# A change to a kernel

A Trainium2 kernel in Tile. Each change is traced through the code before it is run; then its result is given, and at the end why.

## The inputs

From the reference program:

~~~python
D_MODEL = 1024
BATCH = 1
SEQ = 2048
DEPTH = 1
MLSTM_HEADS = 4
MLSTM_HEAD_DIM = 128
MLSTM_WIDTH = MLSTM_HEADS * MLSTM_HEAD_DIM
MLSTM_CHUNK = 128
N_GATES = 4 * MLSTM_HEADS
MLA_HEADS = 4
QK_NOPE = 128
QK_ROPE = 64
V_HEAD = 128
Q_LORA = 256
KV_LORA = 128
MLA_WIDTH = MLA_HEADS * V_HEAD
Q_BLOCK = 128
ROPE_THETA = 10000.0
D_MIX = MLSTM_WIDTH + MLA_WIDTH
OFF_Q = 0
OFF_K = OFF_Q + MLSTM_WIDTH
OFF_V = OFF_K + MLSTM_WIDTH
OFF_O = OFF_V + MLSTM_WIDTH
OFF_G = OFF_O + MLSTM_WIDTH
OFF_CQ = OFF_G + N_GATES
OFF_CKV = OFF_CQ + Q_LORA
OFF_KR = OFF_CKV + KV_LORA
IN_COLS = OFF_KR + QK_ROPE
D_FF = 2816
CONV_WIDTH = 3
PLE_DIM = 256
EPS = 1e-6
kernel_name = 'hybrid_mlstm_mla_convffn_block'
_drawn_inputs = setup_inputs
def setup_inputs(seed: int = 0) -> dict:
    key = jax.random.key(seed)
    ks = jax.random.split(key, 24)
    f32 = jnp.float32
    def nrm(k, shape, scale):
        return jax.random.normal(k, shape, f32) * scale
    def gain(k, shape):
        return 1.0 + 0.02 * jax.random.normal(k, shape, f32)
    gate_i = nrm(ks[4], (DEPTH, 2, MLSTM_HEADS), 0.1)
    gate_f = jnp.linspace(3.0, 6.0, MLSTM_HEADS, dtype=f32) + nrm(ks[5], (DEPTH, 2, MLSTM_HEADS), 0.1)
    b_gates = jnp.stack([gate_i, gate_f], axis=2).reshape(DEPTH, N_GATES)
    return {
        'x': nrm(ks[0], (BATCH, SEQ, D_MODEL), 1.0),
        'p': nrm(ks[1], (DEPTH, BATCH, SEQ, PLE_DIM), 1.0),
        'ln_mix_g': gain(ks[2], (DEPTH, D_MODEL)),
        'w_in': nrm(ks[3], (DEPTH, D_MODEL, IN_COLS), D_MODEL ** -0.5),
        'b_gates': b_gates,
        'conv_qk_w': nrm(ks[6], (DEPTH, CONV_WIDTH, 2 * MLSTM_WIDTH), CONV_WIDTH ** -0.5),
        'conv_qk_b': nrm(ks[7], (DEPTH, 2 * MLSTM_WIDTH), 0.02),
        'mlstm_norm_g': gain(ks[8], (DEPTH, MLSTM_WIDTH)),
        'q_norm_g': gain(ks[9], (DEPTH, Q_LORA)),
        'w_uq': nrm(ks[10], (DEPTH, Q_LORA, MLA_HEADS * (QK_NOPE + QK_ROPE)), Q_LORA ** -0.5),
        'kv_norm_g': gain(ks[11], (DEPTH, KV_LORA)),
        'w_ukv': nrm(ks[12], (DEPTH, KV_LORA, MLA_HEADS * (QK_NOPE + V_HEAD)), KV_LORA ** -0.5),
        'w_out': nrm(ks[13], (DEPTH, D_MIX, D_MODEL), D_MIX ** -0.5),
        'ln_ffn_g': gain(ks[14], (DEPTH, D_MODEL)),
        'w_up': nrm(ks[15], (DEPTH, D_MODEL, 2 * D_FF), D_MODEL ** -0.5),
        'conv_ffn_w': nrm(ks[16], (DEPTH, CONV_WIDTH, 2 * D_FF), CONV_WIDTH ** -0.5),
        'conv_ffn_b': nrm(ks[17], (DEPTH, 2 * D_FF), 0.02),
        'w_down': nrm(ks[18], (DEPTH, D_FF, D_MODEL), D_FF ** -0.5),
        'ple_norm_g': gain(ks[19], (DEPTH, D_MODEL)),
        'w_ple_gate': nrm(ks[20], (DEPTH, D_MODEL, D_MODEL), D_MODEL ** -0.5),
        'w_ple_proj': nrm(ks[21], (DEPTH, PLE_DIM, D_MODEL), PLE_DIM ** -0.5),
        'ple_post_g': gain(ks[22], (DEPTH, D_MODEL)),
        'final_g': gain(ks[23], (D_MODEL,)),
    }
def setup_inputs(seed=0):
    import zlib
    import numpy as np
    out = dict(_drawn_inputs(seed))
    spreads = {}
    factors = {'ln_mix_g': 4.211,
     'conv_qk_b': 64.0,
     'mlstm_norm_g': 31.963,
     'q_norm_g': 8.0,
     'kv_norm_g': 8.0,
     'ln_ffn_g': 4.344,
     'conv_ffn_b': 4.432,
     'ple_norm_g': 64.0,
     'ple_post_g': 56.512,
     'final_g': 8.462}
    for name, (base, spread) in spreads.items():
        noise = np.random.default_rng([zlib.crc32(name.encode()), seed]).standard_normal(out[name].shape)
        drawn = base * np.exp(spread * noise) if base else spread * noise
        out[name] = __import__('jax').numpy.asarray(drawn.astype(out[name].dtype))
    for name, factor in factors.items():
        out[name] = (out[name] * factor).astype(out[name].dtype)
    return out
~~~

## The kernel

This version passes the check below. Parts that the changes do not touch are left out, as marked.

~~~python
from contextlib import ExitStack
import itertools
from itertools import chain
import concourse.bass as bass
import concourse.tile as tile
from concourse import mybir
from concourse.masks import make_identity
from concourse._compat import with_exitstack
F32 = mybir.dt.float32
F32R = mybir.dt.float32r
BF16 = mybir.dt.bfloat16
AF = mybir.ActivationFunctionType
# ... lines 13 to 16 left out
P = 128
S = 2048
D = 1024
KT = D // P
NT = S // P
NH = 4
# ... lines 23 to 32 left out
SB = 512
LAG_T, LAG_X, LAG_R = 1, 2, 2
# ... lines 35 to 37 left out
def pause(n):
    for _ in range(n):
        yield
def _f(ap):
    return ap.bitcast(F32)
def _rot(kind, idx):
    idx = list(idx)
    i = 0
    while True:
        yield f"{kind}{idx[i % len(idx)]}"
        i += 1
class Block:
    def __init__(self, ctx, tc, d):
# ... lines 51 to 53 left out
        self.pw = ctx.enter_context(tc.tile_pool(name="pw", bufs=1))
        self.cst = ctx.enter_context(tc.tile_pool(name="cst", bufs=1))
        self.sm1 = ctx.enter_context(tc.tile_pool(name="sm1", bufs=1))
        self.smp = ctx.enter_context(tc.tile_pool(name="smp", bufs=12))
        self.place = ctx.enter_context(tc.tile_pool(name="place", bufs=1))
# ... lines 59 to 65 left out
        self.qk_d = dt([NT, P, 8, P], F32, name="qk_d")
        self.v_d = dt([NT, P, 512], F32, name="v_d")
        self.o_d = dt([NT, P, 512], F32, name="o_d")
        self.rest_d = dt([P, 4, S], F32, name="rest_d")
# ... lines 70 to 72 left out
        self.wo_d = dt([NH, P, D], F32, name="wo_d")
        self.cb_d = dt([NT, P, NH, 129], F32, name="cb_d")
        self.kn_d = dt([NT, P, NH, P], F32, name="kn_d")
        self.row_d = dt([P, 2, P], F32, name="row_d")
        self.r_d = dt([S], F32, name="r_d")
        self.y_d = dt([NT, P, 8, P], F32, name="y_d")
        self.h1_d = dt([NT, P, D], F32, name="h1_d")
        self.x2_d = dt([P, KT, S], F32, name="x2_d")
        self.t_d = dt([2, 4, P, 4, 512], F32, name="t_d")
        self.s_d = dt([NC2, 2, P, D], F32, name="s_d")
        self.hid_d = dt([NC2, P, S], F32, name="hid_d")
        self.h2_d = dt([NT, P, D], F32, name="h2_d")
    def at(self, tag, shape, dt=F32, name=None):
        pool = {"x": self.px, "w": self.pw}.get(tag[0], self.place)
        return pool.tile(shape, dt, name=name or f"pl_{tag}", tag=tag)
# ... lines 88 to 116 left out
    def run(self, out):
        def pools(es, side, *names):
            for n, b in names:
                setattr(self, "p" + n, es.enter_context(self.tc.tile_pool(
                    name=n, bufs=b, space=PSUM, side=side, reuse_waits="tile")))
# ... lines 122 to 125 left out
        self.attend(chain(tail, self.mlstm()))
# ... lines 127 to 143 left out
    def in_proj(self):
# ... lines 145 to 147 left out
        wrot, rrot, trot, srot = _rot("w", range(9)), _rot("w", range(9, 13)), _rot("t", range(4)), _rot("s", range(3))
        w_in = d["w_in"][0].rearrange("(a b p) c -> a p b c", b=2, p=P)
        def load_w(c0, n, before=None):
            out, raws = [], []
            def load(k2):
                raw = self.at(next(rrot), [P, 2, 512], name="wraw")
                nc.sync.dma_start(raw[:, :, :n], w_in[k2, :, :, c0:c0 + n])
                raws.append(raw)
# ... lines 156 to 159 left out
            for k2 in range(KT // 2):
# ... lines 161 to 163 left out
                for b in range(2):
                    w = self.at(next(wrot), [P, 2, 512], F32R, "wsp")
                    self.split_g(raw[:, b, :n], gcol[:, 2 * k2 + b:2 * k2 + b + 1], w[:, 0, :n], w[:, 1, :n])
                    out.append(w)
            return out
        def nat(st, ws, n):
            ps = self.bank()
            c, o = st // 4, (st % 4) * P
            for kt in range(KT):
                f, k = divmod(kt, 4)
                self.mm3(ps[:, :n], xh[c][f][:, k, o:o + P], xl[c][f][:, k, o:o + P],
                         ws[kt][:, 0, :n], ws[kt][:, 1, :n], kt == 0, kt == KT - 1)
# ... lines 176 to 182 stand in the diff
            nc.scalar.activation(sq, x_t, AF.Square)
            ss = self.at("t7", [P, 4, P], name="x_ss")
            nc.vector.tensor_tensor(ss, sq[:, 0:4], sq[:, 4:8], op=ALU.add)
            nc.vector.tensor_tensor(ss[:, 0:2], ss[:, 0:2], ss[:, 2:4], op=ALU.add)
            ps = self.pml.tile([P, 4], F32, name="ssp", tag="ml")
            for i in range(2):
# ... lines 189 to 196 left out
        def rest(st):
# ... lines 198 to 204 left out
            sc = self.at(next(srot), [P, 6, 32], name="sc6")
            nc.sync.dma_start(sc[:, 0:2], d["rope"][st * P:(st + 1) * P])
            cos, sin, tt = sc[:, 0], sc[:, 1], sc[:, 2:6]
# ... lines 208 to 217 left out
            nc.vector.tensor_tensor(tt[:, 0, :], x1, cos, op=ALU.mult)
            nc.vector.tensor_tensor(tt[:, 1, :], x2, sin, op=ALU.mult)
            nc.vector.tensor_tensor(tt[:, 2, :], x2, cos, op=ALU.mult)
            nc.vector.tensor_tensor(tt[:, 3, :], x1, sin, op=ALU.mult)
            nc.vector.tensor_tensor(nn[:, 384:416], tt[:, 0, :], tt[:, 1, :], op=ALU.subtract)
            nc.vector.tensor_tensor(nn[:, 416:448], tt[:, 2, :], tt[:, 3, :], op=ALU.add)
            nc.vector.tensor_copy(nn[:, 448:512], nn[:, 384:448])
            return nn
        def turn_rest(st, nn):
            pt = self.ppv.tile([P, 4, P], F32, name="rtp", tag="pv")
            for j in range(4):
# ... lines 229 to 235 stand in the diff
        ones = self.cst.tile([P, 4], F32, name="ones")
        nc.vector.memset(ones, 1.0)
        nq, xq = {}, {}
        def turn_in(st):
            x_t = xq.pop(st)
            split_x(st, x_t)
# ... lines 242 to 245 left out
        for st in range(NT + LAG_X):
# ... lines 247 to 251 left out
                self.row_bcast(gn[:, 256:384], d["kv_norm_g"][0], 128)
                bg = self.row_bcast(self.cst.tile([P, 16], F32, name="bg"), d["b_gates"][0], 16)
            if 1 <= st < NT:
                turn_in(st)
            if 0 <= st - LAG_X < NT:
                nq[st - LAG_X] = rest(st - LAG_X)
# ... lines 258 to 263 stand in the diff
            if st < LAG_R:
                turn_rest(NT - LAG_R + st, nq.pop(NT - LAG_R + st))
# ... lines 266 to 271 stand in the diff
            ps = nat(st, ws, 512)
            t = self.at(next(trot), [P, 512], name="vo")
# ... lines 274 to 279 stand in the diff
        pc = self.tbank([P, 32])
        nc.tensor.transpose(pc, cw, self.ident[:32, :32])
# ... lines 282 to 288 stand in the diff
            nc.sync.dma_start(raw, d["w_in"][0, :, j * P:(j + 1) * P].rearrange("(k p) c -> p k c", p=P))
            out = []
            for f in range(2):
                w = self.at(next(wrot), [P, 4, 2, P], F32R, "wqk")
                for k in range(4):
                    kt = 4 * f + k
                    self.split_g(raw[:, kt], gcol[:, kt:kt + 1], w[:, k, 0], w[:, k, 1])
                out.append(w)
            return out
# ... lines 298 to 304 stand in the diff
        def block(j, c, bank):
            ws, h = wqk[j], c // 2
            if (j, h) not in us:
                u = us[j, h] = self.at(next(urot), [P, H + 2], name="u")
                e = h * (H + 1)
                nc.vector.memset(u[:, e:e + 1], 0.0)
            ps = bank()
            for kt in range(KT):
                f, k = divmod(kt, 4)
                self.mm3(ps, ws[f][:, k, 0], ws[f][:, k, 1], xh[c][f][:, k, :], xl[c][f][:, k, :],
                         kt == 0, kt == KT - 1)
                if kt % 2 and kt < KT - 1:
                    pump()
            o = (c % 2) * 512
            nc.vector.tensor_tensor(us[j, h][:, 1 + o:513 + o], ps, rrow[h][:, o:o + 512], op=ALU.mult)
            if c in (1, 2) and (j, 1 - h) in us:
                u = us[j, 0], us[j, 1]
                nc.vector.tensor_copy(u[1][:, 0:1], u[0][:, H:H + 1])
# ... lines 323 to 336 stand in the diff
            for j in range(6):
                wqk[j + 1] = load_qk(j + 1)
                for c in range(4):
                    block(j, c, self.bank)
                    if c:
                        conv(j, c - 1)
                conv(j, 3)
# ... lines 344 to 346 left out
            for _ in side:
                pass
# ... lines 349 to 351 left out
            conv(6, 3)
# ... lines 353 to 356 left out
            conv(6, 2)
            conv(7, 3)
            att = self.attend_begin()
            next(att)
            vals = [self.load_kv(2 + i, w) for i, w in enumerate(("w5", "w7"))]
            block(6, 0, self.bank)
            conv(6, 1)
# ... lines 364 to 378 stand in the diff
        self.ng = getattr(self, "ng", -1) + 1
        pool, tag = ((self.ptr, "tr"), (self.ppv, "pv"), (self.ptr, "tr"), (self.pml, "ml"))[self.ng % 4]
        return pool.tile(shape or [P, 512], F32, name=name, tag=tag)
    def load_kr(self):
        raws = []
        for c in range(2):
            raws.append(self.at(("w5", "w7")[c], [P, 1024], name="krr"))
            self.nc.sync.dma_start(raws[c], self.rest_d[:, 3, c * 1024:(c + 1) * 1024])
        return raws
    def split_kr(self, raws):
        self.kr2, self.krl = [self.at(f"x{14 + i}", [P, S], F32R, f"kr{i}") for i in range(2)]
        for c in range(4):
            sl = slice(c * 512, (c + 1) * 512)
            self.split(raws[c // 2][:, (c % 2) * 512:(c % 2) * 512 + 512], self.kr2[:, sl], self.krl[:, sl])
    def load_kv(self, i, place):
        raw = self.at(place, [P, 1024], name="kvr")
        hs = slice((i % 2) * 1024, (i % 2) * 1024 + 1024)
        self.nc.sync.dma_start(raw, self.vv_d.rearrange("p k c -> p (k c)")[:, hs] if i // 2 else self.rest_d[:, 2, hs])
        return raw
    def split_kv(self, raws, quarters):
        for i in quarters:
# ... lines 400 to 407 left out
            for e in range(2):
                sl = slice((i % 2) * 1024 + e * 512, (i % 2) * 1024 + e * 512 + 512)
                self.split(raws[i % 2][:, e * 512:e * 512 + 512], hi[:, sl], lo[:, sl])
    def absorb(self):
        nc, d = self.nc, self.d
        mm = nc.tensor.matmul
        uq = self.at("w3", [P, NH, 256], name="uqt")
        nc.sync.dma_start(uq, d["w_uq_turned"])
        uk, uv = [self.at(("t4", "t5")[i], [P, NH, P], name="ukvt") for i in range(2)]
        for i, t in enumerate((uk, uv)):
            nc.sync.dma_start(t, d["w_ukv_turned"][:, i])
        self.wqr = []
        for kt in range(2):
            r = self.at(("w13", "w4")[kt], [P, 768], name="wqr")
            nc.sync.dma_start(r, d["w_uq"][0, kt * P:(kt + 1) * P, :])
            self.wqr.append(r)
        def load(h):
            r = self.at("w8", [P, D], name="wor")
# ... lines 426 to 432 stand in the diff
                mm(ps[:, h], uq[:, h, kt * P:(kt + 1) * P], uk[:, h], start=True, stop=True)
            nc.scalar.copy(self.wqr[kt].rearrange("p (h c) -> p h c", h=NH)[:, :, 0:P], ps)
            yield
        for h in range(NH):
            wh, wl = [self.at(t, [P, D], F32R, "woa") for t in ("w5", "w7")]
            self.split(raw, wh, wl)
            if h + 1 < NH:
                raw = load(h + 1)
            us = self.at(f"s{h % 2}", [P, 2, P], F32R, "uvs")
            self.split(uv[:, h], us[:, 0], us[:, 1])
            yield from pause(2)
            for hf in range(2):
                fs = slice(hf * 512, hf * 512 + 512)
                ps = self.gbank()
# ... lines 447 to 453 stand in the diff
        wq = []
        for kt in range(2):
            w = [self.at(("w3", "w5", "w7", "w2")[2 * kt + i], [P, 768], F32R, "wq") for i in range(2)]
            self.split(self.wqr[kt], w[0], w[1])
            wq.append(w)
        rw = lambda kt, i: wq[kt][i].rearrange("p (h c) -> p h c", h=NH)[:, :, P:192]
        def load(c):
            raw = self.at("t4", [P, 2, 256], name="qraw")
            nc.sync.dma_start(raw, self.rest_d[:, 0:2, c * 256:(c + 1) * 256])
            return raw
        raw = load(0)
        for _ in range(3):
            yield
        for c in range(8):
            sl = slice(c * 256, (c + 1) * 256)
# ... lines 469 to 479 left out
            for t in range(2):
                ts = slice(t * P, (t + 1) * P)
                ps = self.gbank([P, NH, 64], "qpr")
                for kt in range(2):
                    self.mm3(ps, ch[:, kt, ts], cl[:, kt, ts], rw(kt, 0), rw(kt, 1), kt == 0, kt == 1)
# ... lines 485 to 487 left out
                tt = self.at("t5", [P, 4, NH, 32], name="qtt")
                ro = self.at("s2", [P, NH, 64], name="qro")
                sr = self.at("t6", [P, NH, P], name="qsr")
                nc.vector.tensor_tensor(tt[:, 0], x1, cos, op=ALU.mult)
                nc.vector.tensor_tensor(tt[:, 1], x2, sin, op=ALU.mult)
                nc.vector.tensor_tensor(tt[:, 2], x2, cos, op=ALU.mult)
                nc.vector.tensor_tensor(tt[:, 3], x1, sin, op=ALU.mult)
                nc.vector.tensor_tensor(ro[:, :, 0:32], tt[:, 0], tt[:, 1], op=ALU.subtract)
                nc.vector.tensor_tensor(ro[:, :, 32:64], tt[:, 2], tt[:, 3], op=ALU.add)
# ... lines 497 to 500 left out
                for i in range(2):
                    h = 2 * t + i
                    ws = slice(h * 192, h * 192 + P)
# ... lines 504 to 512 left out
                so = so2[:, t]
                nc.scalar.copy(so.bitcast(F32R), p2)
                nc.sync.dma_start(self.q_d[:, c, :, 1, ts].rearrange("h p t -> p h t"), so)
            nc.sync.dma_start(self.q_d[:, c, :, 0, :].rearrange("h p t -> p h t"), o)
    def gates(self):
        nc = self.nc
# ... lines 519 to 526 stand in the diff
        V = nc.vector
        pbank = lambda: self.pml.tile([P, P], F32, name="gps", tag="ml")
        def flip(dst, src):
            V.tensor_copy(dst[0:64], src[0:64])
            V.tensor_copy(dst[64:128], src[64:128, ::-1])
# ... lines 532 to 538 stand in the diff
            flip(o, pt)
            return o
        zero, sel, selt = tl(), tl(), tl()
        V.memset(zero, 0.0)
        V.memset(sel, 0.0)
        cm = self.sm1.tile([P, 16], F32, name="cm")
# ... lines 545 to 547 left out
        gi = yield from to_units(0)
        gf = yield from to_units(1)
# ... lines 550 to 564 left out
        V.tensor_scalar(lf, gf, 0.0, None, op0=ALU.min)
        V.scalar_tensor_tensor(lf, pl, -2.0, lf, op0=ALU.mult, op1=ALU.add)
        g, b, m = tl(), tl(), tl()
        V.tensor_tensor_scan(g, zero, lf, 0.0, op0=ALU.add, op1=ALU.add)
        V.tensor_tensor(b, gi, g, op=ALU.subtract)
        V.tensor_tensor_scan(m, b, b, -3.0e38, op0=ALU.max, op1=ALU.max)
# ... lines 571 to 577 stand in the diff
        V.tensor_copy(rr, pt)
        ms = self.sm1.tile([P, 17], F32, name="ms")
        V.memset(ms[:, 0:1], 0.0)
# ... lines 581 to 587 stand in the diff
        V.tensor_tensor(mg[:, 0], pt, cm, op=ALU.mult)
        V.tensor_reduce(mp, mg[:, 0], axis=AX.X, op=ALU.add)
        pt = pbank()
        nc.tensor.transpose(pt, o, self.ident)
        V.tensor_copy(cols["b"], pt)
        mu, it, em, wl = tl(), tl(), tl(), tl()
        V.tensor_scalar(mu, m, mp, None, op0=ALU.max)
        V.tensor_scalar(nml, mu[:, P - 1:P], -1.0, None, op0=ALU.mult)
        nc.scalar.activation(it, mu, AF.Exp, bias=mp, scale=-1.0)
        V.tensor_tensor(em, g, mu, op=ALU.add)
        nc.scalar.activation(em, em, AF.Exp, scale=-1.0)
        nc.scalar.activation(wl, b, AF.Exp, bias=nml)
        nc.scalar.activation(so, mp, AF.Exp, bias=nml)
        for i, t in enumerate((mu, it)):
# ... lines 602 to 618 stand in the diff
    def mlstm(self):
        nc = self.nc
        mm = nc.tensor.matmul
        hc = lambda n, r, j: self.cols[n].rearrange("p (r c h) -> p r c h", r=2, h=NH)[:, r, j]
        mbank = lambda s: self.pml.tile(s, F32, name="mb", tag="ml")
        def load_v(c):
# ... lines 625 to 633 left out
        def state(r, j, kk, v1, old, new):
            kn, kw = kk[:, 0], kk[:, 1]
            nc.vector.scalar_tensor_tensor(kw, kn, KSCALE, hc("w", r, j).unsqueeze(2).broadcast_to([P, NH, P]),
                                           op0=ALU.mult, op1=ALU.mult)
            yield from pause(3)
            for hp in range(2):
# ... lines 640 to 648 left out
                yield from pause(2)
# ... lines 650 to 652 left out
        def load_k(c):
            kT = self.at(f"w{5 + c % 2}", [P, NH, P], name="kTb")
            nc.sync.dma_start(kT, self.qk_d[c, :, 4:8, :])
            return kT, load_v(c)
        nxt = load_k(NT - 1)
        yield from pause(5)
        for c in range(NT - 1, 0, -1):
# ... lines 660 to 666 stand in the diff
            nc.sync.dma_start(self.cb_d[c - 1], new)
            cb = new
        cf = self.at("t2", [P, NH, 129], name="cf")
        nc.vector.memset(cf, 0.0)
        for c in range(NT):
            qk = self.at(f"w{5 + c % 2}", [P, 8, P], name="qk")
            nc.sync.dma_start(qk, self.qk_d[c])
# ... lines 674 to 677 left out
            for r in range(2):
# ... lines 679 to 682 left out
                rows.append(rw)
            og = self.at("t6", [P, 512], name="og")
            nc.sync.dma_start(og, self.o_d[c])
            if c < NT - 1:
                kk = self.at("w12", [P, 2, NH, P], name="kk")
                if c == 0:
                    turn_k(kk[:, 0], qk[:, 4:8, :])
                else:
                    nc.sync.dma_start(kk[:, 0], self.kn_d[c])
# ... lines 692 to 709 left out
            yield from pause(4)
            cst = [cf, cb]
            den = self.stat(8, "den").rearrange("p (r h) -> p r h", r=2)
            hy = self.at("w11", [P, 2, NH, P], name="hy")
            hh = hy[:, 0]
            for r in range(2):
                j = c if r == 0 else NT - 1 - c
                for hp in range(2):
# ... lines 718 to 722 left out
                    hs = slice(hp * 2, hp * 2 + 2)
# ... lines 724 to 734 left out
                    yield from pause(3)
            if c < NT - 1:
                cn = self.at(f"t{2 + (c + 1) % 2}", [P, NH, 129], name="cf")
                yield from state(0, c, kk, v1, cf, cn)
                cf = cn
            ssq = self.stat(4, "dsq")
            for h in range(NH):
                nc.scalar.activation(hy[:, 1, h, :], hh[:, h, :], AF.Square, accum_out=ssq[:, h:h + 1])
            r4 = self.rsq(ssq, NH, 1.0 / P)
            for h in range(NH):
                nc.vector.scalar_tensor_tensor(hh[:, h, :], hh[:, h, :], r4[:, h:h + 1], og[:, h * P:(h + 1) * P],
                                               op0=ALU.mult, op1=ALU.mult)
            yield from pause(4)
            pt = mbank([P, NH, P])
# ... lines 749 to 755 stand in the diff
        mm = nc.tensor.matmul
        prot, kh, kl, qv = _rot("w", (2, 1, 0)), self.kh, self.kl, {}
        rsums = self.gt.rearrange("p a b -> p (a b)")
        def load_q(h, pr):
            q = self.at(f"w{4 - pr % 2}", [P, 4, 256], F32R, "q_t")
            nc.sync.dma_start(_f(q[:, 2:4]), self.q_d[h, pr])
            qv[h, pr] = q
        def split_q(h, pr):
            q = qv[h, pr]
            self.split(_f(q[:, 2]), q[:, 0], q[:, 1])
        class Tile:
            pass
        def score_bank(s, kb):
# ... lines 769 to 771 left out
            ks = slice(kb * 512, (kb + 1) * 512)
# ... lines 773 to 779 left out
            s.banks.append(ps)
# ... lines 781 to 790 left out
        def expo(s, kb):
            if kb % 2 == 0:
                s.pe = self.at(next(prot), [P, 2, 512], name="pe")
            nc.scalar.activation(s.pe[:, kb % 2], s.banks[kb], AF.Exp, bias=s.nm, scale=ASCALE,
                                 accum_out=s.rs[:, kb:kb + 1])
            s.p.append(s.pe[:, kb % 2])
# ... lines 797 to 815 left out
    def attend(self, side):
# ... lines 817 to 820 left out
        ptrot = chain(itertools.islice(_rot("x", (8, 9, 4, 5, 6, 7, 0, 1, 2, 3)), 100), _rot("x", (8, 9, 4, 5, 6, 7)))
        class Tile:
            pass
        def transp(s, kb, pts):
            o = (s.qt % 2) * P
            if s.qt % 2 == 0:
                pts.append(self.at(next(ptrot), [P, 2, 4, 256], F32R, "pt"))
# ... lines 828 to 831 left out
        def pv(w, half):
            h, pr, pts = w.h, w.pr, w.pts
            if half == 0:
                w.ps = self.ppv.tile([P, 256], F32, name="ppv", tag="pv")
            vh, vl = self.vh, self.vl
            for kb in (2 * half, 2 * half + 1):
                for j in range(4):
                    kt = kb * 4 + j
                    ks = slice(kt * P, (kt + 1) * P)
                    self.mm3(w.ps, vh[:, ks], vl[:, ks], pts[kb][:, 0, j, :], pts[kb][:, 1, j, :],
                             kt == 0, kt == NT - 1)
            if half == 1:
# ... lines 844 to 850 stand in the diff
        due = [0.0]
        def pump():
            due[0] += rate
            if due[0] >= 1:
                next(side, None)
                due[0] -= 1
        rsums = self.gt.rearrange("p a b -> p (a b)")
        def sums(half):
            pt = self.tbank([NH * 8, P])
            nc.tensor.transpose(pt, rsums[:, half * NH * 8:(half + 1) * NH * 8], self.ident)
            o = self.at("u2", [NH * 8, P], name="ri")
            nc.scalar.copy(o, pt)
            nc.sync.dma_start(self.ri_d[half * 8:half * 8 + 8].rearrange("c h t -> (c h) t"), o)
        cur, self.wo = self.first, []
        pts, pend = [], None
        for i, (h, qt) in enumerate(seq):
# ... lines 867 to 877 left out
            if nxt is None:
                self.ps0 = self.pml.tile([P, 512], F32, name="wo0", tag="ml")
                self.out_mm(self.ps0, self.y0, range(4), slice(0, 512))
            for op in order:
# ... lines 882 to 893 left out
                elif op == "V" and qt % 2:
                    pend = Tile()
                    pend.h, pend.pr, pend.pts = h, qt // 2, pts
# ... lines 897 to 904 left out
        for _ in side:
            pass
# ... lines 907 to 912 left out
    def transpose_out(self, xn, otag, dst, two=True):
        nc = self.nc
        if two:
            pt = self.two([P, KT, P], "nt_p")
            pt = (pt[:, 0:4], pt[:, 4:8])
        else:
            pt = (self.tbank(), self.tbank())
        xo = self.at(otag, [P, KT, P], name="nt_o")
        for f in range(2):
            for j in range(4):
# ... lines 923 to 929 stand in the diff
        nc.sync.dma_start(raw, self.d["w_out"][0, k * P:(k + 1) * P, :] if k < 4 else self.wo_d[k - 4])
        w = self.at(f"x{k}", [P, 2, D], F32R, f"wo{k}")
        self.split(raw, w[:, 0], w[:, 1])
        self.wo.append(w)
    def load_y(self, c):
        yr = self.at(f"w{5 + c % 2}", [P, 8, P], name="yr")
        self.nc.sync.dma_start(yr, self.y_d[c])
        rb = self.row_bcast(self.at(f"u{c % 2}", [P, 512], name="rb"), self.ri_d[c].rearrange("h t -> (h t)"), 512)
        ya = yr[:, 4:8].rearrange("p h t -> p (h t)")
        self.nc.vector.tensor_tensor(ya, ya, rb, op=ALU.mult)
# ... lines 940 to 944 left out
        for f in range(2):
            ys.append(self.at(("w4", "w9")[f], [P, 2, 4, P], F32R, "yhl"))
            self.split(yr[:, 4 * f:4 * f + 4], ys[f][:, 0], ys[f][:, 1])
        return ys
    def out_mm(self, ps, y, ks, fs):
        for k in ks:
            w = self.wo[k]
            yk = y[k // 4][:, :, k % 4]
            self.mm3(ps, yk[:, 0], yk[:, 1], w[:, 0, fs], w[:, 1, fs], k == 0, k == KT - 1)
    def out_proj(self):
# ... lines 955 to 959 left out
        for k in range(4, KT):
# ... lines 961 to 964 left out
        self.orot = _rot("t", range(6))
        sums = self.sums(0)
        for c in range(NT):
# ... lines 968 to 973 left out
            if 9 <= c < 13:
                next(sums)
# ... lines 976 to 980 left out
            for hf in range(2):
                fs = slice(hf * 512, (hf + 1) * 512)
                begun = c == 0 and hf == 0
                ps = self.ps0 if begun else self.bank()
                self.out_mm(ps, y, range(4 if begun else 0, KT), fs)
                nc.vector.tensor_tensor(xt[:, fs], xt[:, fs], ps, op=ALU.add)
# ... lines 987 to 990 left out
            prev = (xt, "w11", self.x2_d[:, :, c * P:(c + 1) * P])
            y, xt = nxt
        self.pending = prev
    def load_taps(self):
        d = self.d
        self.cw = []
        for a in range(4):
# ... lines 998 to 1000 left out
            self.cw.append(cw)
    def ffn_taps(self):
        nc = self.nc
        nct = 2 * NC2
        self.taps = self.cst.tile([P, 4, nct], F32, name="fcw")
        self.edge = self.cst.tile([P, nct, 2], F32, name="edge")
        for a, cw in enumerate(self.cw):
            pc = self.tbank([P, nct])
            nc.tensor.transpose(pc, cw, self.ident[:nct, :nct])
            nc.vector.tensor_copy(self.taps[:, a, :], pc)
    OPX = {"B11": (8, 9), "T1": (12, 13), "T2": (14, 15), "B21": (0, 1), "T3": (2, 3), "T4": (4, 5), "B22": (6, 7)}
    PAIRS = (("w3", "w4"), ("x10",), ("w5", "w6"), ("x11",), ("w8", "w9"))
    def sums(self, b):
# ... lines 1014 to 1017 left out
        for k in range(4):
            r = []
            for i in range(4):
                kt, o = k + i // 2 * 4, t0 + i % 2 * SB
                r.append(self.at(f"t{i}", [P, SB], name="tsum"))
                nc.sync.dma_start(r[i], self.x2_d[:, kt, o:o + SB])
            b11, b12, b21, b22 = r
            tt = nc.vector.tensor_tensor
# ... lines 1026 to 1028 left out
            tt(b12, b12, b11, op=ALU.subtract)
            tt(b22, b22, b12, op=ALU.subtract)
            tt(b11, b22, b11, op=ALU.subtract)
            tt(b21, b21, b22, op=ALU.subtract)
# ... lines 1033 to 1039 left out
    def op_places(self, n):
        return [self.at(f"x{x}", [P, 4, SB], F32R, f"op{e}") for x, e in zip(self.OPX[n], "hl")]
    def load_op(self, b, n):
        hi, lo = self.xop[n] = self.op_places(n)
        for k in range(4):
            raw = self.at(next(self.orot), [P, SB], name="opr")
# ... lines 1046 to 1053 left out
    def up_load(self, i):
        nc = self.nc
        b, c = divmod(i, NC2)
        w = lambda half, k0, k1: self.d["w_up"][0, k0 * P:k1 * P, (half * NC2 + c) * P:(half * NC2 + c + 1) * P].rearrange(
# ... lines 1058 to 1060 left out
        if b == 0:
            g, v = [self.at(t, [P, KT, P], name="fwr") for t in tags[i % 2 * 2:i % 2 * 2 + 2]]
            nc.sync.dma_start(g, w(0, 0, KT))
            nc.sync.dma_start(v, w(1, 0, KT))
            self.raw[i] = g, v
            return
        g = self.at(tags[0], [P, KT, P], name="fwr")
        nc.sync.dma_start(g, w(0, 0, KT))
        v = self.at(tags[1], [P, 4, P], name="fwr")
        nc.sync.dma_start(v, w(1, 4, KT))
# ... lines 1071 to 1084 left out
    def up_prep(self, i):
# ... lines 1086 to 1093 left out
        d = self.at(("w2", "w10")[i % 2], [P, 2, SB], F32R, "fwd")
# ... lines 1095 to 1098 left out
        else:
            sv, sg = flat(raw[1]), g
            lo, hi = slice(0, SB), slice(SB, D)
            tt = nc.vector.tensor_tensor
            tt(sv[:, hi], sv[:, lo], sv[:, hi], op=ALU.add)
            tt(sv[:, lo], g[:, lo], sv[:, lo], op=ALU.subtract)
        ops["S3"], ops["S1"] = self.up_pair(sv)
        if not b:
            nc.sync.dma_start(self.s_d[c, 0], sv)
            tt(sg[:, lo], sv[:, hi], sg[:, lo], op=ALU.subtract)
            tt(sg[:, hi], sg[:, hi], sg[:, lo], op=ALU.subtract)
# ... lines 1110 to 1114 left out
    def up(self):
        nc = self.nc
        taps, edge = self.taps, self.edge
        tt = nc.vector.tensor_tensor
        T = slice(0, SB), slice(SB, 2 * SB)
        class Pair:
            pass
        def prod(out, w, x, more=False):
            wh, wl = w
            xh, xl = self.xop[x]
            for k in range(4):
                ks = slice(k * P, (k + 1) * P)
                self.mm3(out, wh[:, ks], wl[:, ks], xh[:, k], xl[:, k], not more and k == 0, k == 3, more)
        def load(b, n):
            for _ in self.load_op(b, n):
                pass
        def rest(s):
            prod(s.y, s.ops["A22"], "T4", True)
            tt(s.uv[:, 2:2 + SB], s.p1, s.y, op=ALU.add)
            prod(s.z, s.ops["S4"], "B22", True)
            tt(s.ug[:, 2 + SB:2 + 2 * SB], s.ug[:, 2 + SB:2 + 2 * SB], s.z, op=ALU.add)
        def conv(s):
            b, c = divmod(s.i, NC2)
            ts = []
            for half, u in enumerate((s.ug, s.uv)):
                ct = half * NC2 + c
                if b:
# ... lines 1142 to 1148 stand in the diff
                                                   op0=ALU.mult, op1=ALU.add)
                nc.scalar.copy(edge[:, ct], u[:, 2 * SB:2 * SB + 2])
# ... lines 1151 to 1161 stand in the diff
                self.pend_o = self.at(otag, [P, KT, P], name="nt_o")
            pt = s.spare.rearrange("p (k t) -> p k t", t=P)
            for j in range(4):
                kt = f * 4 + j
                nc.tensor.transpose(pt[:, j, :], xn[:, kt * P:(kt + 1) * P], self.ident)
            nc.scalar.copy(self.pend_o[:, f * 4:f * 4 + 4], pt)
            if f:
                nc.sync.dma_start(dst, self.pend_o)
        prev, n = None, 2 * NC2
        sums = self.sums(1)
        for i in range(n):
# ... lines 1173 to 1177 left out
            x, s.y, s.z, s.spare = xy[:, 0], xy[:, 1], zs[:, 0], zs[:, 1]
            prod(x, s.ops["A11"], "B11")
            s.p1 = self.at(f"t{6 + i % 2}", [P, SB], name="p1")
            nc.scalar.copy(s.p1, x)
            if first:
                load(0, "B21")
# ... lines 1184 to 1189 stand in the diff
                turn(s, 1)
            if prev:
                rest(prev)
            if i == NC2:
# ... lines 1194 to 1199 stand in the diff
                load(0, "T3")
            if last:
                load(1, "T2")
            if i + 1 < n:
                self.up_prep(i + 1)
            if i + 2 < n:
# ... lines 1206 to 1212 left out
            if prev:
                conv(prev)
            prod(s.y, s.ops["S3"], "T3", True)
            s.uv = self.at("u2", [P, 2 * SB + 2], name="uv")
            tt(s.uv[:, 2 + SB:2 + 2 * SB], s.p1, s.y, op=ALU.add)
            tt(s.uv[:, 2 + SB:2 + 2 * SB], s.uv[:, 2 + SB:2 + 2 * SB], s.z, op=ALU.add)
            if first:
                load(0, "T4")
                load(0, "B22")
            if last:
                load(1, "T3")
# ... lines 1224 to 1231 stand in the diff
        e = self.cst.tile([P, 2, nct], F32, name="elast")
        self.hl = self.cst.tile([P, NC2], F32, name="hlast")
        tt(e[:, 0], edge[:, :, 0], taps[:, 0], op=ALU.mult)
        tt(e[:, 1], edge[:, :, 1], taps[:, 1], op=ALU.mult)
        tt(e[:, 0], e[:, 0], taps[:, 3], op=ALU.add)
        tt(e[:, 0], e[:, 0], e[:, 1], op=ALU.add)
        nc.scalar.activation(e[:, 1, 0:NC2], e[:, 0, 0:NC2], AF.Silu)
# ... lines 1239 to 1245 stand in the diff
            w = self.at(next(self.wdrot), [P, 2, D], F32R, "fw")
            self.split(raw, w[:, 0], w[:, 1])
            return w
        return load_w
    def down(self, out):
        nc, d = self.nc, self.d
        nb = S // SB
        load_w, hrot = self.wdown, _rot("w", (12, 2, 3))
        def load_hid(b, j):
            raw = self.at(next(hrot), [P, 2, SB], name="hraw")
            m = SB - 1 if b == nb - 1 else SB
            nc.sync.dma_start(raw[:, :, :m], self.hid_d[2 * j:2 * j + 2, :, b * SB:b * SB + m].rearrange("c p t -> p c t"))
# ... lines 1258 to 1265 left out
        for j in range(NC2 // 2):
            hid.append(load_hid(0, j))
        for b in range(nb):
            last = b == nb - 1
            if last:
                ple = self.ple(out)
                next(ple)
                self.wdrot = _rot("x", (13, 10, 11))
            acc = [self.two([P, D], "facc") for _ in range(SB // P)]
            h1s = []
            for c in range(NC2):
                if c == NC2 // 2:
                    for t, tag in enumerate(("w6", "w8", "w7", "w9")):
                        h1s.append(self.at(tag, [P, D], name="fh1"))
                        nc.sync.dma_start(h1s[t], self.h1_d[b * (SB // P) + t])
                w = self.wd0[c] if b == 0 and c < 2 else load_w(c)
                if last and 11 <= c < 21:
                    next(ple)
                h = hid[c // 2][:, :, c % 2]
                for t in range(SB // P):
                    ts = slice(t * P, (t + 1) * P)
                    for hf in range(2):
                        fs = slice(hf * 512, (hf + 1) * 512)
                        self.mm3(acc[t][:, fs], h[:, 0, ts], h[:, 1, ts], w[:, 0, fs], w[:, 1, fs], c == 0, c == NC2 - 1)
                if c % 2 and not last:
                    nxt.append(load_hid(b + 1, c // 2))
# ... lines 1292 to 1296 left out
        for _ in ple:
            pass
    def ple(self, out):
        nc, d = self.nc, self.d
        def load_w(src, k, place):
            raw = self.at(next(self.rrot), [P, D], name="pwr")
# ... lines 1303 to 1312 left out
        def norm_x(st):
            h2 = self.at(("w13", "w5", "w11")[st % 3], [P, D], name="h2")
            nc.sync.dma_start(h2, self.h2_d[st])
            ssq = self.stat(1, "nt_s")
            nc.scalar.activation(self.at("t6", [P, D], BF16, "junk"), h2, AF.Square, accum_out=ssq)
# ... lines 1318 to 1321 left out
        def turn_x(st, xn):
            x = self.at(f"x{14 + st % 2}", [P, 2, D], F32R, "x3s")
            pt = self.two([P, KT, P], "nt_p")
# ... lines 1325 to 1328 left out
            for f in range(2):
                fs = slice(f * 512, f * 512 + 512)
                self.split(pt[:, f * 4:f * 4 + 4].rearrange("p k t -> p (k t)"), x[:, 0, fs], x[:, 1, fs])
# ... lines 1332 to 1340 left out
        for k in range(2):
            wpj.append(load_w(d["w_ple_proj"][0], k, self.HID[k]))
            yield
        for k in range(KT):
            wg.append(load_w(d["w_ple_gate"][0], k, self.HID[2 + k]))
            yield
        for st in range(NT):
            e = st % 2
            h2 = h2n.pop(st)
            pj = self.at(("w6", "w7")[e], [P, D], name="pj")
            ps = self.two([P, D], "pjp")
            for hf in range(2):
                fs = slice(hf * 512, (hf + 1) * 512)
                for k in range(2):
                    self.mm3(ps[:, fs], ph[:, 0, k], ph[:, 1, k], wpj[k][:, 0, fs], wpj[k][:, 1, fs], k == 0, k == 1)
# ... lines 1356 to 1366 left out
            for i in range(len(cuts) - 1):
                fs = slice(cuts[i], cuts[i + 1])
                ps = self.two([P, cuts[i + 1] - cuts[i]], "pgp")
                for k in range(KT):
                    ks = slice(k * P, (k + 1) * P)
                    self.mm3(ps, x[:, 0, ks], x[:, 1, ks], wg[k][:, 0, fs], wg[k][:, 1, fs], k == 0, k == KT - 1)
                nc.scalar.activation(gt[:, fs], ps, AF.Sigmoid)
                nc.vector.tensor_tensor(pj[:, fs], pj[:, fs], gt[:, fs], op=ALU.mult)
                nc.vector.tensor_tensor(h2[:, fs], h2[:, fs], pj[:, fs], op=ALU.add)
                nc.scalar.activation(gt[:, fs], h2[:, fs], AF.Square, accum_out=s2[:, i:i + 1])
                nc.vector.tensor_tensor(h2[:, fs], h2[:, fs], gfin[:, fs], op=ALU.mult)
# ... lines 1378 to 1397 left out
def kernel(**inputs):
# ... lines 1399 to 1401 left out
    from concourse.bass_utils import run_bass_kernel_spmd as _run
# ... lines 1403 to 1411 left out
    src["g_turned"] = _np.ascontiguousarray(src.pop("ln_mix_g")[0].reshape(KT, P).T)
    src["x_turned"], src["p_turned"] = turned(src["x"][0]), turned(src.pop("p")[0, 0])
# ... lines 1414 to 1421 left out
~~~

## The check

Each version is built for the chip and then run in the instruction-level simulator with its race detector on. The run must end, and the outputs must be finite and agree with the reference within bounds. A version can fail by a data race, a semaphore race, a deadlock, NaN or inf, wrong values, a read of memory that it has not written, or a refusal by the build. The simulator fills memory that was never written with NaN and refuses most reads of bytes that still belong to an earlier tile. Tile gives a tile its slot at its first write; tiles of one tag take their slots in the order in which the code first writes them, while other ready work may be reordered; a deadlock over slots is found when the kernel is built. The race detector takes semaphore waits and drains, with what follows from them, as order. Queue order serves between TensorE's matmuls and transposes, except in the row-tile case below; on another engine it does not order a compute instruction's write after an earlier compute instruction's read, whatever the distance. It also counts as data races, when nothing orders them, two engines on one PSUM bank and 32-partition quadrant, reads included; two matmuls from different row tiles of one tiling mode into one bank and quadrant; and two Pool instructions in which different Q7 cores both read or both write the same 16 partitions, the cores being counted from each operand's start partition. A wait on an engine's compute instruction covers its earlier compute instructions. Most reads of SBUF or PSUM bytes last written under another tensor's name are refused, padding included.

## Change 1, to the kernel above

~~~diff
--- before.py
+++ after.py
@@ -176,7 +176,9 @@
             return ps
         def load_x(st):
             t = self.at(next(rrot), [P, KT, P], name="x_t")
-            nc.sync.dma_start(t, d["x_turned"][:, :, st * P:(st + 1) * P])
+            for f in range(1 if st else 2):
+                fs = slice(0, KT) if st else slice(4 * f, 4 * f + 4)
+                nc.sync.dma_start(t[:, fs], d["x_turned"][:, fs, st * P:(st + 1) * P])
             return t
         def ssq_x(st, x_t):
             sq = self.at("w13", [P, KT, P], name="x_sq")
@@ -229,7 +231,7 @@
                 nc.tensor.transpose(pt[:, j, :], nn[:, j * P:(j + 1) * P], self.ident)
             rt = self.at(f"u{st % 2}", [P, 4, P], name="rt")
             nc.scalar.copy(rt, pt)
-            nc.sync.dma_start(self.rest_d[:, :, st * P:(st + 1) * P], rt)
+            nc.scalar.dma_start(self.rest_d[:, :, st * P:(st + 1) * P], rt)
         gcol = self.cst.tile([P, KT], F32, name="gcol")
         nc.sync.dma_start(gcol, d["g_turned"])
         rcol = self.cst.tile([P, NT], F32, name="rcol")
@@ -258,6 +260,7 @@
             if 0 <= st - LAG_X - LAG_R < NT:
                 turn_rest(st - LAG_X - LAG_R, nq.pop(st - LAG_X - LAG_R))
         nc.sync.dma_start(self.r_d.rearrange("(t p) -> p t", p=P), rcol)
+        gates = self.gates()
         ws = load_w(OFF_V, 512)
         for st in range(NT):
             ps = nat(st, ws, 512)
@@ -266,6 +269,7 @@
             t = self.at(next(trot), [P, 512], name="vo")
             nc.vector.tensor_scalar(t, ps, rcol[:, st:st + 1], None, op0=ALU.mult)
             nc.sync.dma_start(self.v_d[st], t)
+            next(gates, None)
         ws = load_w(OFF_O, 512)
         go = self.row_bcast(self.at("t6", [P, 512], name="go"), d["mlstm_norm_g"][0], 512)
         for st in range(NT):
@@ -274,6 +278,9 @@
             nc.scalar.activation(t, ps, AF.Sigmoid, scale=rcol[:, st:st + 1])
             nc.vector.tensor_tensor(t, t, go, op=ALU.mult)
             nc.sync.dma_start(self.o_d[st], t)
+            next(gates, None)
+        for _ in gates:
+            pass
         cw = self.at("w13", [32, P], name="cw")
         nc.sync.dma_start(cw[0:24], d["conv_qk_w"][0].rearrange("t (j p) -> (t j) p", p=P))
         nc.sync.dma_start(cw[24:32], d["conv_qk_b"][0].rearrange("(j p) -> j p", p=P))
@@ -282,7 +289,7 @@
         cwt = self.cst.tile([P, 4, 8], F32, name="cwt")
         nc.vector.tensor_copy(cwt.rearrange("p a b -> p (a b)"), pc)
         H = S // 2
-        side = chain(self.absorb(), self.gates(), self.q_up())
+        side = chain(self.absorb(), self.q_up())
         urot, wrot = _rot("u", (0, 1, 2)), _rot("w", (6, 9, 10, 11))
         def load_qk(j):
             raw = self.at("w12", [P, KT, P], name="wraw")
@@ -298,7 +305,7 @@
         rrow = [self.row_bcast(self.at(f"w{i}", [P, H], name="rrow"), self.r_d[i * H:(i + 1) * H], H) for i in range(2)]
         due = [0.0]
         def pump():
-            due[0] += 1.26
+            due[0] += 0.96
             while due[0] >= 1:
                 next(side, None)
                 due[0] -= 1
@@ -323,14 +330,18 @@
                 nc.vector.tensor_copy(u[0][:, H + 1:H + 2], u[1][:, 1:2])
             pump()
         def conv(j, c):
+            silu(j, c, taps(j, c))
+        def taps(j, c):
             t = self.at(next(trot), [P, 512], name="ct")
             uu, o = us[j, c // 2], (c % 2) * 512
             nc.scalar.activation(t, uu[:, o:o + 512], AF.Identity, bias=cwt[:, 3, j:j + 1], scale=cwt[:, 0, j:j + 1])
             for tap in (1, 2):
                 nc.vector.scalar_tensor_tensor(t, uu[:, o + tap:o + tap + 512], cwt[:, tap, j:j + 1], t,
                                                op0=ALU.mult, op1=ALU.add)
+            return t
+        def silu(j, c, t):
             nc.scalar.activation(t, t, AF.Silu)
-            nc.sync.dma_start(self.qk_d[4 * c:4 * c + 4, :, j, :].rearrange("c p t -> p c t"),
+            nc.scalar.dma_start(self.qk_d[4 * c:4 * c + 4, :, j, :].rearrange("c p t -> p c t"),
                               t.rearrange("p (c t) -> p c t", t=P))
         us, wqk = {}, {0: load_qk(0)}
         with self.tc.manual_schedule(engines={mybir.EngineType.PE}):
@@ -364,15 +375,18 @@
             conv(6, 0)
             next(att)
             block(7, 1, self.gbank)
-            conv(7, 2)
             next(att)
             block(7, 0, self.gbank)
-            conv(7, 1)
-            conv(7, 0)
         def tail():
             for i in range(2):
                 self.split_kv(vals, (2 + i,))
                 yield
+            ts = []
+            for c in (2, 1, 0):
+                ts.append(taps(7, c))
+                yield
+            for c, t in zip((2, 1, 0), ts):
+                silu(7, c, t)
             yield from pause(6)
         return tail()
     def gbank(self, shape=None, name="gb"):
@@ -426,7 +440,7 @@
             nc.sync.dma_start(r, d["w_out"][0, 512 + h * P:512 + (h + 1) * P, :])
             return r
         raw = load(0)
-        yield from pause(3)
+        yield from pause(5)
         for kt in range(2):
             ps = self.gbank([P, NH, P])
             for h in range(NH):
@@ -447,7 +461,7 @@
                 self.mm3(ps, us[:, 0], us[:, 1], wh[:, fs], wl[:, fs], True, True)
                 o = self.at(f"t{6 + hf}", [P, 512], name="woo")
                 nc.scalar.copy(o, ps)
-                nc.sync.dma_start(self.wo_d[h, :, fs], o)
+                nc.scalar.dma_start(self.wo_d[h, :, fs], o)
             yield
     def q_up(self):
         nc, d = self.nc, self.d
@@ -519,8 +533,8 @@
         gt = self.gt.rearrange("p (r f h) c -> p r f h c", r=2, f=2)
         call = self.at("t7", [P, 4, P], name="cols")
         self.cols = cols = {n: call[:, i] for i, n in enumerate("bwes")}
-        mem = [self.at(f"w{i}", [P, 8, P], name="gtmp") for i in (5, 7, 8)]
-        mem.append(self.at("t6", [P, 4, P], name="gtm6"))
+        mem = [self.at(f"u{i}", [P, 8, P], name="gtmp") for i in range(3)]
+        mem.append(self.at("t4", [P, 4, P], name="gtm4"))
         slots = iter([m[:, i] for m in mem for i in range(m.shape[1])])
         tl = lambda: next(slots)
         col = lambda n: self.sm1.tile([P, 1], F32, name=n)
@@ -532,7 +546,7 @@
         def to_units(f):
             g = tl()
             V.tensor_copy(g.rearrange("p (r c h) -> p r h c", r=2, h=4), gt[:, :, f])
-            yield from pause(2)
+            yield
             pt = pbank()
             nc.tensor.transpose(pt, g, self.ident)
             o = tl()
@@ -571,7 +585,7 @@
         mg = self.sm1.tile([P, 2, 16], F32, name="mg")
         V.tensor_scalar(mg[:, 0], cm, m[:, P - 1:P], None, op0=ALU.mult)
         V.tensor_scalar(mg[:, 1], cm, g[:, P - 1:P], None, op0=ALU.mult)
-        yield from pause(8)
+        yield
         pt = self.pml.tile([P, 2, 16], F32, name="gps", tag="ml")
         nc.tensor.matmul(pt, sel, mg, start=True, stop=True)
         rr = self.sm1.tile([P, 2, 16], F32, name="rr")
@@ -581,7 +595,7 @@
         V.tensor_tensor_scan(ms[:, 1:17], rr[:, 0, :], rr[:, 1, :], 0.0, op0=ALU.max, op1=ALU.add)
         o = tl()
         flip(o, b)
-        yield from pause(3)
+        yield
         pt = self.pml.tile([P, 16], F32, name="gps", tag="ml")
         nc.tensor.matmul(pt, selt, ms[:, 0:16], start=True, stop=True)
         mp, nml, so = col("mp"), col("nml"), col("so")
@@ -602,17 +616,17 @@
             o = tl()
             flip(o, t)
             nc.sync.dma_start(self.row_d[:, i], o)
-        yield from pause(6)
+        yield
         for n, t in (("w", wl), ("e", em)):
             o = tl()
             flip(o, t)
-            yield from pause(2)
+            yield
             pt = pbank()
             nc.tensor.transpose(pt, o, self.ident)
             V.tensor_copy(cols[n], pt)
         sb = tl()
         V.tensor_copy(sb, so.broadcast_to([P, P]))
-        yield from pause(2)
+        yield
         pt = pbank()
         nc.tensor.transpose(pt, sb, self.ident)
         V.tensor_copy(cols["s"], pt)
@@ -660,7 +674,7 @@
             kT, v1 = nxt if c == NT - 1 else load_k(c)
             kk = self.at(("w9", "w12")[c % 2], [P, 2, NH, P], name="kk")
             turn_k(kk[:, 0], kT)
-            nc.sync.dma_start(self.kn_d[c], kk[:, 0])
+            nc.scalar.dma_start(self.kn_d[c], kk[:, 0])
             yield
             new = self.at(f"t{4 + (c - 1) % 2}", [P, NH, 129], name="cb")
             yield from state(1, NT - 1 - c, kk, v1, cb, new)
@@ -749,7 +763,7 @@
             for h in range(NH):
                 nc.tensor.transpose(pt[:, h, :], hh[:, h, :], self.ident)
             nc.scalar.copy(hy[:, 1], pt)
-            nc.sync.dma_start(self.y_d[c, :, 0:4, :], hy[:, 1])
+            nc.scalar.dma_start(self.y_d[c, :, 0:4, :], hy[:, 1])
             yield
     def attend_begin(self):
         nc = self.nc
@@ -844,7 +858,7 @@
                 rb = self.at(f"s{pr % 3}", [P, 2, P], name="ya")
                 nc.scalar.copy(rb, w.ps.rearrange("p (a t) -> p a t", a=2))
                 for i in range(2):
-                    nc.sync.dma_start(self.y_d[2 * pr + i, :, 4 + h, :], rb[:, i])
+                    nc.scalar.dma_start(self.y_d[2 * pr + i, :, 4 + h, :], rb[:, i])
         seq = [(h, qt) for h in range(NH) for qt in range(NT)]
         order = "s0 E1 . s1 E2 . . t0 . s2 . E3 . t1 . s3 . . X e0 t2 . . t3 V . .".split()
         rate = SIDE / (len(seq) * order.count("."))
@@ -923,7 +937,7 @@
                 kt = f * 4 + j
                 nc.tensor.transpose(pt[f][:, j, :], xn[:, kt * P:(kt + 1) * P], self.ident)
             nc.scalar.copy(xo[:, f * 4:f * 4 + 4], pt[f])
-        nc.sync.dma_start(dst, xo)
+        nc.scalar.dma_start(dst, xo)
     def load_wo(self, k):
         nc = self.nc
         raw = self.at("w13" if k < 4 else ("w13", "w12")[k % 2], [P, D], name="wor")
@@ -1142,7 +1156,7 @@
                     nc.vector.tensor_copy(u[:, 0:2], edge[:, ct])
                 else:
                     nc.vector.memset(u[:, 0:2], 0.0)
-                t = self.at(("w7", "w11")[half], [P, 2 * SB], name="fgv")
+                t = self.at(("w7", "w11")[half ^ s.i % 2], [P, 2 * SB], name="fgv")
                 nc.scalar.activation(t, u[:, 0:2 * SB], AF.Identity, bias=taps[:, 3, ct:ct + 1], scale=taps[:, 0, ct:ct + 1])
                 for tap in (1, 2):
                     nc.vector.scalar_tensor_tensor(t, u[:, tap:tap + 2 * SB], taps[:, tap, ct:ct + 1], t,
@@ -1151,11 +1165,11 @@
                 if half == 0:
                     nc.scalar.activation(t, t, AF.Silu)
                 ts.append(t)
-            tt(ts[1], ts[1], ts[0], op=ALU.mult)
+            tt(ts[0], ts[1], ts[0], op=ALU.mult)
             if b:
-                nc.sync.dma_start(self.hid_d[c, :, 2 * SB - 1:4 * SB - 1], ts[1])
+                nc.sync.dma_start(self.hid_d[c, :, 2 * SB - 1:4 * SB - 1], ts[0])
             else:
-                nc.sync.dma_start(self.hid_d[c, :, 0:2 * SB - 1], ts[1][:, 1:])
+                nc.sync.dma_start(self.hid_d[c, :, 0:2 * SB - 1], ts[0][:, 1:])
         def turn(s, f):
             xn, otag, dst = self.pending
             if f == 0:
@@ -1184,6 +1198,9 @@
             if last:
                 load(1, "B11")
             prod(s.z, s.ops["S1"], "T1")
+            if i == n - 1:
+                self.wdown = self.down_weights()
+                self.wd0 = [self.wdown(0)]
             if last:
                 load(1, "T1")
             if i == 1:
@@ -1194,6 +1211,8 @@
                 load(1, "T4")
                 load(1, "B22")
             prod(s.y, s.ops["S2"], "T2")
+            if i == n - 1:
+                self.wd0.append(self.wdown(1))
             s.ug = self.at(f"u{i % 2}", [P, 2 * SB + 2], name="ug")
             tt(s.ug[:, 2 + SB:2 + 2 * SB], s.p1, s.y, op=ALU.add)
             if first:
@@ -1224,8 +1243,6 @@
             if c in (6, 9, 12, 15) and b == 0:
                 next(sums)
             prev = s
-        self.wdown = self.down_weights()
-        self.wd0 = [self.wdown(c) for c in range(2)]
         rest(prev)
         conv(prev)
         nct = 2 * NC2
@@ -1239,7 +1256,7 @@
         tt(self.hl, e[:, 1, 0:NC2], e[:, 0, NC2:nct], op=ALU.mult)
     HID = (8, 9, 12, 0, 1, 2, 3, 4, 5, 6, 7)
     def down_weights(self):
-        self.wdrot, self.rrot = _rot("x", (14, 15, 13, 10, 11)), _rot("w", (0, 1))
+        self.wdrot, self.rrot = _rot("x", (13, 14, 15, 10, 11)), _rot("w", (0, 1))
         def load_w(c):
             raw = self.at(next(self.rrot), [P, D], name="fwr")
             self.nc.sync.dma_start(raw, self.d["w_down"][0, c * P:(c + 1) * P, :])
~~~

### Trace

**Step 1. The hunks in order.**
- `load_x`: tile 0 is loaded by two DMAs (k 0–3 and 4–7), other tiles by one; tags w9–w12.
- `turn_rest`: the store to `rest_d` moves from SP to ACT.
- `in_proj`: `gates = self.gates()` is created after the `r_d` store, stepped once per V tile and once per O tile, then drained before `cw`.
- `side` becomes `chain(self.absorb(), self.q_up())`; the pump rate goes from 1.26 to 0.96.
- `conv` is split into `taps` and `silu`; the `qk_d` store moves to ACT.
- `conv(7, 2)`, `(7, 1)`, `(7, 0)` move into `tail`.
- `absorb`: pause 3 becomes 5; the `wo_d` store moves to ACT.
- `gates`: scratch moves from w5, w7, w8, t6 to u0–u2 and t4; pauses shrink.
- `kn_d`, `y_d` (two places) and `dst` in `transpose_out`: stores move to ACT.
- FFN `conv`: tags w7/w11 alternate with `s.i`, and the product goes into `ts[0]`.
- `up`: the first two down weights load inside trip n-1; `wdrot` now starts x13, x14, x15.

**Step 2. `load_x`.**
For st = 0, `range(2)` gives slices 0:4 and 4:8, which together cover all eight k. For st = 1 and st = 15, `range(1)` gives 0:KT. Every byte is written before `ssq_x` reads it.

**Step 3. DMA stores moved to ACT.**
ACT is an HWDGE issuer, and these are plain fp32 copies between SBUF and DRAM, with no cast or accumulate. The Trainium skill's DMA page says issuing engines do not order DMAs, only completion semaphores do. Both the SBUF source and the DRAM tile remain Tile-tracked objects, so the later reads, such as `self.qk_d[c]` in `load_k`, carry dependencies on the stores. No order here was supplied by hand.

**Step 4. Gates: inputs and scratch.**
Does `gates` read `gt` before it is complete? It is created after the loop to NT + LAG_X, whose last `rest(st - LAG_X)` is tile 15. The gate-writing lines of `rest` are left out, but the move keeps `gates` behind all the `rest` calls.

Scratch u0–u2 holds 8·128·4 = 4096 bytes per tile against 1026·4 = 4104 for the `u` tile of the same tag, so no slot grows there. The slots number 8+8+8+4 = 28, as before. Earlier u0/u1 users are the `rt` tiles, which end at their store. Later users are the `u` tiles in `block`, first written after `for _ in gates: pass`. Tag t4 is next taken by `ukvt` in `absorb`, also later. All these scratch lives end inside `gates`, so u and t4 are clean.

Moving off t6 is needed because `go` takes t6 while `gates` is half done; that pair no longer meets.

**Step 5. Gates: outputs that outlive it.**
The results are not in scratch: `call = self.at("t7", [P, 4, P], name="cols")` and `self.cols = cols = {...}`, written through `V.tensor_copy(cols["b"], pt)`, `cols[n]` and `cols["s"]`. That line is context, still t7.

Who reads them? `mlstm` defines `hc = lambda n, r, j: self.cols[n]...` and `state` uses `hc("w", r, j)` in its `scalar_tensor_tensor`. So the `cols` tile lives from the V phase until the `mlstm` steps that run inside `attend(chain(tail, self.mlstm()))`.

Question: does anything take t7 in between? Earlier, `x_ss` used t7, before `gates`; harmless. In `absorb`, the loop has `o = self.at(f"t{6 + hf}", [P, 512], name="woo")`. With hf = 0 the tag is t6, with hf = 1 it is t7. This runs for h = 0..3, so four `woo` tiles are requested on t7.

In the old order, `chain(self.absorb(), self.gates(), self.q_up())` put all four t7 `woo` tiles before `cols`. In the new order `gates` finishes first, then `absorb` runs from `side`, so t7 is asked for while `cols` still has later readers.

**Step 6. What the slot does.**
`at` sends tag t7 to `self.place`, opened with `bufs=1`. One slot exists. Its holder is `cols`, first written by `V.tensor_copy(cols["b"], pt)`. A tile is released after all its accessors, and those include `mlstm`'s reads.

Trip h = 0, hf = 0: `woo` in t6 gets its slot once `go` has been read. Trip h = 0, hf = 1: `nc.scalar.copy(o, ps)` is the first write of `woo` in t7, and it must wait until `state` and the rest of `mlstm` have read `cols`.

Could `mlstm` run ahead to free it? `ps` for hf = 1 comes from `self.gbank()`, which rotates tr, pv, tr, ml, and is not released before that copy. The following side matmuls and `block(…, self.gbank)` draw from these pools, and PE is under `manual_schedule` there, so that PE work keeps program order. The counts of those banks are left out, but the cycle also closes by data: `mlstm` loads `qk_d`, whose q/k tiles are produced by `block`/`conv` interleaved with `absorb` on the ordered PE, and PE must get past later `gbank` tiles, including those in `absorb` for h = 1..3. Each of those t7 copies is stuck in turn, so their banks stay held until the rotation returns to one. The wait is circular: `woo` waits for `mlstm`, and `mlstm` waits for PE work queued behind `woo`'s held bank.

**Step 7. Could this be a stale read instead?**
If the slot were handed over early, `mlstm` would read bytes of `woo`. Release depends on all accessors of `cols`, so the handover does not happen early; the slot is never granted. Lines 519–526 are partly left out, yet nothing after `V.tensor_copy(cols["s"], pt)` copies the columns elsewhere: `mlstm` starts on the next printed line.

**Step 8. `taps`, `tail`.**
`ts` holds three tiles of `trot`; if that stays t0–t3, three live tiles fit in four tags. `mlstm`'s `t2`, `t4` tiles come after `tail` in the chain. `conv(7, 3)` used `us[7, 1]`, whose tile is still read by `taps(7, 2)` later; `urot` takes no newer tile after `block(7, …)` in the printed lines. This closes.

**Step 9. FFN `conv`.**
`half ^ s.i % 2` parses as `half ^ (s.i % 2)`. For i = 0 the halves use w7, w11; for i = 1, w11, w7. Each pair is distinct. `tt(ts[0], ts[1], ts[0], …)` is in place and elementwise, and the store reads `ts[0]`. Correct.

**Step 10. Early down weights.**
At i = n-1, `self.wdown(0)` takes x13 after `prod(s.z, …, "T1")`, whose operands are x12 and x13. `self.wdown(1)` takes x14 after `prod(s.y, …, "T2")` on x14, x15. No later trip reads either, and `up_prep(i + 1)` is skipped. The raw tags w0/w1 depend on `up_load` tags that are left out, so nothing is claimed about them.

**Step 11. Weighing.**
One fault stands out and is present on every schedule: moving `gates` ahead of `absorb` leaves `cols` alive in single-slot t7 while `absorb` asks for t7. The forecast is a slot deadlock, which the build should find before any value is computed.

Verdict before the run: it deadlocks (chance of passing: 4 in 100).

### Result

The version deadlocked.

~~~text
DeadlockException: Deadlock detected!
Tile u_3119 (needed by I-3120, InstMemset from kernel.py::317) is waiting for a slot of tag 'u2' of pool 'place' (bufs=1); all of that tag's slots are held by u_2731.
Tile qraw_2833 (needed by I-2834, InstDMACopy from kernel.py::476) is waiting for a slot of tag 't4' of pool 'place' (bufs=1); all of that tag's slots are held by qraw_2809.
Tile woo_2623 (needed by I-2624, InstTensorCopy from kernel.py::463) is waiting for a slot of tag 't7' of pool 'place' (bufs=1); all of that tag's slots are held by cols_1426.
Tile qcs_2835 (needed by I-2836, InstDMACopy from kernel.py::488) is waiting for a slot of tag 's0' of pool 'place' (bufs=1); all of that tag's slots are held by uvs_2689.
Tile u_3301 (needed by I-3302, InstMemset from kernel.py::317) is waiting for a slot of tag 'u0' of pool 'place' (bufs=1); all of that tag's slots are held by u_2843.
Tile gb_2747 (needed by I-2748, InstMatmult from kernel.py::103) is waiting for a slot of tag 'ml' of pool 'ml' (bufs=1); all of that tag's slots are held by gb_2619.
Tile u_3415 (needed by I-3416, InstMemset from kernel.py::317) is waiting for a slot of tag 'u1' of pool 'place' (bufs=1); all of that tag's slots are held by u_3010.
Tile woa_2760 (needed by I-2762, InstTensorCopy from kernel.py::94) is waiting for a slot of tag 'w5' of pool 'pw' (bufs=1); all of that tag's slots are held by woa_2683.
Tile cq_2830 (needed by I-2831, InstTensorCopy from kernel.py::94) is waiting for a slot of tag 'w8' of pool 'pw' (bufs=1); all of that tag's slots are held by wor_2687.
Tile qcs_3044 (needed by I-3045, InstDMACopy from kernel.py::488) is waiting for a slot of tag 's1' of pool 'place' (bufs=1); all of that tag's slots are held by uvs_2764.
Tile wraw_3281 (needed by I-3282, InstDMACopy from kernel.py::296) is waiting for a slot of tag 'w12' of pool 'pw' (bufs=1); all of that tag's slots are held by wraw_2990.
[cut]
~~~

## Trying a fix

Steps 5 and 6 found this fault: woo_2623, written at kernel.py::463, waits for single-slot t7 held by cols_1426, which mlstm still reads. gb_2619 then keeps bank ml from gb_2747. The hf = 1 output needs another place; t4 is free once uk's matmuls end.

~~~diff
--- before.py
+++ after.py
@@ -460,5 +460,5 @@
                 ps = self.gbank()
                 self.mm3(ps, us[:, 0], us[:, 1], wh[:, fs], wl[:, fs], True, True)
-                o = self.at(f"t{6 + hf}", [P, 512], name="woo")
+                o = self.at(("t6", "t4")[hf], [P, 512], name="woo")
                 nc.scalar.copy(o, ps)
                 nc.scalar.dma_start(self.wo_d[h, :, fs], o)
~~~

Tag t7 then stays with cols from gates to mlstm. Both uk and woo take 2048 bytes; uk's last reads precede the head loop, and qraw takes t4 only after absorb, so every wait on t4 points backwards. The earlier order already kept cols alive during q_up. Left-out users of u0 to u2 in tail or attention, and of w0 and w1 beside the early down weights, are the remaining risk, judged small. Chance of passing: 85 in 100.

The patched version passed the check.

The pass confirms that taking `woo` off t7 ends the deadlock; nothing was run on a chip. The patch cures the fault for the check and keeps every hunk of the change. It gives up one overlap: `q_up`'s first `qraw` load now has to wait for the last `woo` in t4 to be stored. Sending both halves through t6 would also keep t7 free, with each copy waiting for the other half's store; that was not run.

## Why change 1 failed

The deciding rule is that a tag with `bufs=1` has one slot, granted in the order of first writes and held until all its tile's accessors, here last `mlstm`'s reads, are done. It comes from the code and the stated slot rule. In the older kernel the chain ran `absorb` before `gates`, so all four t7 `woo` tiles came before `cols`, and `q_up` asks for no t7 tile in the printed lines.

On a chip. The build stops while the instructions are being ordered, so no program exists and nothing reaches a chip.

The trace in hindsight. The forecast was right, and steps 5 and 6 decided it.

Step 7 is false in "Lines 519–526 are partly left out": the hunk that starts there covers all eight lines, and they stand in the diff.

Step 4 counts every `rt` tile as an earlier user of u0/u1, but `turn_rest` for tile 15 runs in V trip 1, after `gates` took its first step in trip 0. In the printed lines `gates` has by then written only in u0, and that `rt` takes u1. The patched version passed with this order unchanged.

Step 4 also says that `go` takes t6 "while `gates` is half done". The printed lines do not bear this out: after the change they hold eight yields in `gates`, so it ends in the V loop, before `go` is made, unless the left-out lines add at least eight more.

Step 6 left the bank cycle open with "The counts of those banks are left out". The rotation in `gbank` is printed: with two banks taken first by the kt loop, h = 0, hf = 1 gets `ml`, and h = 2, hf = 1 is the next to want it. Those are likely gb_2619 and gb_2747. The pool depth of one is settled by the message.

Step 10's w0/w1 doubt is not settled by the first result, but the patched version passed with the same down-weight lines.

To carry over. When a generator is moved ahead of another in a chain, list the tiles that outlive it, here `cols` on a `bufs=1` tag, and look for later tiles of the same tag. Such a tile may wait for the old one's last reader, but that reader must not need any work that waits behind the new tile.
